# A change to a kernel

A Trainium2 kernel in Tile. Each change is traced through the code before it is run; then its result is given, and at the end why.

## The inputs

From the reference program:

~~~python
D_MODEL = 1024
BATCH = 1
SEQ = 256
DEPTH = 2
CHUNK = 64
N_MEM = 256
ROPE_THETA = 10000.0
LN_EPS = 1e-5
POOL_GROUPS = 4
POOL_GROUP_DIM = 128
POOL_WINDOWS = (2, 4, 8, 16)
POOL_WIDTH = POOL_GROUPS * POOL_GROUP_DIM
ATT_HEADS = 8
ATT_HEAD_DIM = 64
ATT_WIDTH = ATT_HEADS * ATT_HEAD_DIM
IDX_HEADS = 8
IDX_HEAD_DIM = 64
TOPK_MAX = 256
Q_BLOCK = 128
MEM_HEADS = 4
MEM_HEAD_DIM = 128
MEM_WIDTH = MEM_HEADS * MEM_HEAD_DIM
N_BRANCH = 3
BRANCH_WIDTH = 512
IN_WIDTHS = (POOL_WIDTH, ATT_WIDTH, ATT_WIDTH, ATT_WIDTH, IDX_HEADS * IDX_HEAD_DIM,
             IDX_HEAD_DIM, IDX_HEADS, MEM_WIDTH, N_BRANCH * D_MODEL)
D_IN = sum(IN_WIDTHS)
N_EXPERTS = 16
N_GROUPS = 4
EXPERTS_PER_GROUP = N_EXPERTS // N_GROUPS
TOP_K_EXPERTS = 2
GROUP_SCORE_TOPK = 2
D_EXPERT = 512
MOE_BLOCK = 128
DN_ALPHA = (2 * DEPTH) ** 0.25
DN_BETA = (8 * DEPTH) ** -0.25
kernel_name = 'hybrid_pool_dsa_mem_moe_deepnorm'
_drawn_inputs = setup_inputs
def setup_inputs(seed: int = 0) -> dict:
    key = jax.random.key(seed)
    ks = jax.random.split(key, 20)
    f32 = jnp.float32
    nrm = lambda k, shape, scale: jax.random.normal(k, shape, f32) * scale
    return {
        'x': nrm(ks[0], (BATCH, SEQ, D_MODEL), 1.0),
        'mem': nrm(ks[1], (BATCH, N_MEM, D_MODEL), 1.0),
        'positions': jnp.broadcast_to(jnp.arange(SEQ, dtype=jnp.int32)[None], (BATCH, SEQ)),
        'w_in': nrm(ks[2], (DEPTH, D_MODEL, D_IN), D_MODEL ** -0.5),
        'b_in': nrm(ks[3], (DEPTH, D_IN), 0.02),
        'pool_w': nrm(ks[4], (DEPTH, POOL_GROUPS, POOL_GROUP_DIM, POOL_GROUP_DIM), POOL_GROUP_DIM ** -0.5),
        'pool_scale': 1.0 + nrm(ks[5], (DEPTH, POOL_WIDTH), 0.02),
        'w_mem_kv': nrm(ks[6], (DEPTH, D_MODEL, 2 * MEM_WIDTH), D_MODEL ** -0.5),
        'w_br': nrm(ks[7], (DEPTH, N_BRANCH, BRANCH_WIDTH, D_MODEL), DN_BETA * BRANCH_WIDTH ** -0.5),
        'w_out': nrm(ks[8], (DEPTH, D_MODEL, D_MODEL), DN_BETA * D_MODEL ** -0.5),
        'ln1_g': 1.0 + nrm(ks[9], (DEPTH, D_MODEL), 0.02),
        'ln1_b': nrm(ks[10], (DEPTH, D_MODEL), 0.02),
        'w_router': nrm(ks[11], (D_MODEL, N_EXPERTS), D_MODEL ** -0.5),
        'router_bias': nrm(ks[12], (N_EXPERTS,), 0.01),
        'w1': nrm(ks[13], (DEPTH, N_EXPERTS, D_MODEL, D_EXPERT), D_MODEL ** -0.5),
        'w3': nrm(ks[14], (DEPTH, N_EXPERTS, D_MODEL, D_EXPERT), D_MODEL ** -0.5),
        'w2': nrm(ks[15], (DEPTH, N_EXPERTS, D_EXPERT, D_MODEL), DN_BETA * D_EXPERT ** -0.5),
        'ln2_g': 1.0 + nrm(ks[16], (DEPTH, D_MODEL), 0.02),
        'ln2_b': nrm(ks[17], (DEPTH, D_MODEL), 0.02),
    }
def setup_inputs(seed=0):
    import zlib
    import numpy as np
    out = dict(_drawn_inputs(seed))
    spreads = {}
    factors = {'b_in': 3.962, 'pool_scale': 6.046}
    for name, (base, spread) in spreads.items():
        noise = np.random.default_rng([zlib.crc32(name.encode()), seed]).standard_normal(out[name].shape)
        drawn = base * np.exp(spread * noise) if base else spread * noise
        out[name] = __import__('jax').numpy.asarray(drawn.astype(out[name].dtype))
    for name, factor in factors.items():
        out[name] = (out[name] * factor).astype(out[name].dtype)
    return out
~~~

## The kernel

This version passes the check below. Parts that the changes do not touch are left out, as marked.

~~~python
import math
from contextlib import ExitStack
import numpy as np
import concourse.bacc as _bacc
import concourse.bass as bass
import concourse.tile as tile
from concourse import mybir
from concourse.bass_utils import run_bass_kernel_spmd
F32 = mybir.dt.float32
F32R = mybir.dt.float32r
BF = mybir.dt.bfloat16
I32 = mybir.dt.int32
U32 = mybir.dt.uint32
AF = mybir.ActivationFunctionType
OP = mybir.AluOpType
AX = mybir.AxisListType
PSUM = bass.MemoryType.PSUM
D = 1024
T = 256
NL = 2
NE = 16
CAP = 64
ALPHA = float((2 * NL) ** 0.25)
EPS = 1e-5
WINDOWS = (2, 4, 8, 16)
LOOK = 2
BACK = 2.0
POLL = 2
GLIM = 2.6
VLIM = 1.0
TOL = 0.0
HOOK = None
C_ID, C_RK, C_I4, C_SGN, C_INVF, C_N = 0, 128, 192, 196, 197, 198
P_BC, P_PS, P_LN, P_RB, P_N = 0, 90, 98, 162, 178
L_WR, L_FIX, L_ONE, L_TRI, L_N = 0, 128, 192, 320, 448
B_IQ, B_Q, B_K, B_MQ, B_U, B_G, B_IKW, NB = 0, 4, 8, 12, 16, 20, 44, 45
class Clock:
    WAIT = 0.15
    SAME = {"P": 0.0, "V": 0.12, "A": 0.12, "G": 0.12}
    def __init__(self):
        self.c = {e: 0.0 for e in "PVAG"}
        self.w, self.r, self.banks, self.psum = {}, {}, {}, set()
    @staticmethod
    def _key(a):
        ap = a.ap
        lo = a.offset % ap[0][0]
        return a.tensor.name, lo, lo + sum((c - 1) * st for st, c in ap[1:]) + 1
    @staticmethod
    def _size(a):
        n = 1
        for _, c in a.ap[1:]:
            n *= c
        return n
    def when(self, a, e):
        n, lo, hi = self._key(a)
        return max([t + (self.WAIT if by != e else self.SAME[e]) for l, h, t, by in self.w.get(n, ()) if l < hi and lo < h], default=0.0)
    def now(self, e):
        return max(self.c[e], self.c["P"])
    def alloc(self, tag, bufs, t):
        b = self.banks.setdefault(tag, [None] * bufs)
        old = b[-bufs]
        n = t.tensor.name
        b.append(n)
        self.psum.add(n)
        self.w[n] = [(0, 1 << 20, self.r.get(old, 0.0), "")]
        return t
    def bank(self, tag, k):
        b = self.banks.get(tag)
        if b is None:
            return 0.0
        bufs = {"pj": 2, "at": 4, "tr": 2}[tag]
        return max(self.r.get(b[len(b) - bufs + i], 0.0) for i in range(k))
# ... lines 73 to 89 left out
    def add(self, e, outs, ins, kind):
        t = self.c[e]
        for a in ins + outs:
            t = max(t, self.when(a, e))
        t += self.cost(e, outs, ins, kind)
        self.c[e] = t
        for a in ins:
            n = a.tensor.name
            self.r[n] = max(self.r.get(n, 0.0), t)
        for a in outs:
            n, lo, hi = self._key(a)
            self.w[n] = [x for x in self.w.get(n, ()) if not (lo <= x[0] and x[1] <= hi)] + [(lo, hi, t, e)]
class Engine:
    def __init__(self, eng, key, clock):
        self.eng, self.key, self.clock = eng, key, clock
    def __getattr__(self, kind):
        f = getattr(self.eng, kind)
        def call(*args, **kw):
            aps = [a for a in args if hasattr(a, "tensor")]
            outs = [kw[k] for k in ("out", "accum_out") if k in kw]
            if "out" not in kw:
                outs.insert(0, aps.pop(0))
            ins = aps + [v for k, v in kw.items() if k not in ("out", "accum_out") and hasattr(v, "tensor")]
            self.clock.add(self.key, outs, ins, kind)
            r = f(*args, **kw)
            if HOOK is not None:
                HOOK(r, self.key, self.clock.c[self.key], outs[0].tensor.name)
            return r
        return call
def body(tc, out, xT, xtok, memT, pos, cst, par, lay, pw, vb, lnr, wi, wik, wm, wb, wo, w1, w3, w2):
# ... lines 120 to 122 left out
    V, S, G, PE = (Engine(e, k, clk) for e, k in ((nc.vector, "V"), (nc.scalar, "A"), (nc.gpsimd, "G"), (nc.tensor, "P")))
    ctx.enter_context(tc.manual_schedule())
    cp = ctx.enter_context(tc.tile_pool(name="cp", bufs=1))
    slots = ctx.enter_context(tc.tile_pool(name="slots", bufs=1))
    sm = ctx.enter_context(tc.tile_pool(name="sm", bufs=2))
    ps = ctx.enter_context(tc.tile_pool(name="ps", bufs=2, space=PSUM))
    def pj(name):
        return clk.alloc("pj", 2, ps.tile([128, 512], F32, name=name, tag="pj", bufs=2))
    def at(name):
        return clk.alloc("at", 4, ps.tile([128, 512], F32, name=name, tag="at", bufs=4))
    def tr(name):
        return clk.alloc("tr", 2, ps.tile([128, 512], F32, name=name, tag="tr", bufs=2))
    NH = 24
# ... lines 136 to 141 left out
    def take(name, shape, dt=F32):
        assert fl_, (name, sorted(held))
        h = fl_.pop(0)
        held[name] = h
        return slots.tile(shape, dt, name=name, tag=h)
    def again(slot, name, shape, dt=F32):
        return slots.tile(shape, dt, name=name, tag=held[slot])
    def pump():
        while nxt[0] < len(stream) and fl_ and len(live) < limit[0]:
            key, shape, src = stream[nxt[0]]
            t = take("ck_" + "_".join(map(str, key)), shape)
            if key == (NL - 1, "w2", NE // 2 - 1, 3):
                for n in range(2):
                    nc.sync.dma_start(t[:, 4 * n:4 * n + 4], src[:, 4 * n:4 * n + 4])
            else:
                nc.sync.dma_start(t, src)
            live[key] = t
            nxt[0] += 1
    def free(*names):
        for n in names:
            fl_.append(held.pop(n))
        pump()
    def ring(n):
        limit[0] = n
        pump()
    def get(*key):
        return live[key]
    def done(*key):
        live.pop(key)
        free("ck_" + "_".join(map(str, key)))
    def done_as(name, *key):
        live.pop(key)
        held[name] = held.pop("ck_" + "_".join(map(str, key)))
    def plan(l):
        def add(key, src, c):
            stream.append(((l,) + key, [128, src.shape[-1] // c, c], src.rearrange("p (k c) -> p k c", c=c)))
# ... lines 178 to 180 left out
        for nm in order:
# ... lines 182 to 204 left out
    C = cp.tile([128, C_N], F32, name="C")
    P = cp.tile([128, P_N], F32, name="P")
    xt = cp.tile([128, 2, D], F32, name="xt")
    ident = C[:, C_ID:C_ID + 128]
    tri = cp.tile([128, 128], BF, name="tri")
    ones = cp.tile([128, 128], BF, name="ones")
    half = cp.tile([128, 2], F32, name="half")
    gs8 = cp.tile([128, 2, 8], F32, name="gs8")
    Z = {}
    def bc1(a, n):
        return a.rearrange("p (o k) -> p o k", o=1).broadcast_to([128, n, a.shape[-1]])
    def bcl(a, n):
        return a.rearrange("p (k o) -> p k o", o=1).broadcast_to([128, a.shape[-1], n])
    def bias(l, b):
        return P[:, P_BC + l * NB + b:P_BC + l * NB + b + 1]
    def ln_col(l, w, k):
        o = P_LN + (l * 4 + w) * 8 + k
        return P[:, o:o + 1]
# ... lines 223 to 241 left out
    def chain(g):
        chains.append([g, None])
    def flag(*names):
        return False, lambda: all(n in flags for n in names)
    def rdy(*aps, bank=None, n=1, e="P"):
        return True, lambda: (all(clk.when(a, e) <= clk.now(e) + (e != "P") * TOL for a in aps)
                              and (bank is None or clk.bank(bank, n) + clk.WAIT <= clk.now(e)))
    deferred = []
    def run_deferred():
        while deferred:
            deferred.pop(0)()
    def unit(view, a, b, fn):
        queue.append((first.pop() if first else split(view, a, b), fn))
        run_deferred()
        if len(queue) > LOOK:
            step()
    def step():
        (h, lo), fn = queue.pop(0)
        fn(h, lo)
        run_chains()
    def flush():
        while queue:
            run_deferred()
            step()
        run_deferred()
    def settle(upto=None):
        while chains and upto not in flags:
            n = len(chains), clk.c["P"]
            run_chains()
            if (len(chains), clk.c["P"]) == n:
                k = [c[1] for c in chains]
                run_chains(True)
                if k == [c[1] for c in chains]:
                    assert queue
                    flush()
    def split_x(raw, nm):
        hi = take(nm + "_h", [128, 8, 256], F32R)
        lo = take(nm + "_l", [128, 8, 256], F32R)
        for q in range(4):
            qs = slice(2 * q, 2 * q + 2)
            S.copy(hi[:, qs], raw[:, qs])
            V.tensor_tensor(lo[:, qs], raw[:, qs], hi[:, qs].bitcast(F32), op=OP.subtract)
        return hi, lo
    nsplit = [0]
    nmm = [0]
    def split(view, a, b):
        t = again(f"sp{nsplit[0] % 3}", "wsp", [128, 2, 1024], F32R)
        hi = t[:, 0, 0:a * b].rearrange("p (a b) -> p a b", b=b)
        lo = t[:, 1, 0:a * b].rearrange("p (a b) -> p a b", b=b)
        S.copy(hi, view)
        nsplit[0] += 1
        fast = clk.c["G"] + 2.3 < clk.c["P"] + GLIM and clk.c["V"] > clk.c["P"] + VLIM
        (G if fast else V).tensor_tensor(lo, view, hi.bitcast(F32), op=OP.subtract)
        return hi, lo
    def mm3(p, ah, al, bh, bl, first, last):
        PE.matmul(p, ah, bh, start=first, stop=False)
        PE.matmul(p, ah, bl, start=False, stop=False)
        PE.matmul(p, al, bh, start=False, stop=last)
        nmm[0] += 1
        if not last and nmm[0] % POLL == 0:
            run_chains()
    def unit_cm(l, nm, i, c, x, evac, m=128, last=False):
        ck = get(l, nm, i)
        def fn(h, lo):
            p = pj(nm)[0:m, 0:256]
            for k in range(8):
                mm3(p, h[:, k], lo[:, k], x[0][:, k], x[1][:, k], k == 0, k == 7)
            evac(p)
        unit(ck[:, :, c * m:(c + 1) * m], 8, m, fn)
        if last:
            done(l, nm, i)
    def units_cm4(l, nm, x, evac, which=(0, 1)):
        for i in which:
            for c in range(2):
                def ev(p, b=2 * i + c):
                    evac(b, p)
                    if b == 3:
                        flags[nm] = 1
                unit_cm(l, nm, i, c, x, ev, last=c == 1)
    def units_tm(l, nm, x, evac):
        for hf in range(2):
            ck = get(l, nm, hf)
            box = []
            for u in range(2):
                def fn(h, lo, u=u, hf=hf, box=box):
                    if u == 0:
                        box.extend((at if hf else pj)(nm) for _ in range(2))
                    for i in range(2):
                        for kk in range(4):
# ... lines 331 to 338 left out
                unit(ck[:, 4 * u:4 * u + 4, :], 4, 256, fn)
            done(l, nm, hf)
    def swaps(s, t):
        for a, b in ((0, 32), (32, 0), (64, 96), (96, 64)):
            if a < 64:
                S.copy(s[a:a + 32], t[b:b + 32])
            else:
                V.tensor_copy(s[a:a + 32], t[b:b + 32])
                yield
    def rotate(t, s, nb):
        G.tensor_tensor(s, s, bc1(Z["sin"], nb), op=OP.mult)
        V.tensor_tensor(t, t, bc1(Z["cos"], nb), op=OP.mult)
        yield rdy(s, e="V")
        V.tensor_tensor(t, t, s, op=OP.add)
    def rstd_of(mv, meanwhile=None):
        ve = sm.tile([128, 2], F32, name="ve", tag="ve")
        y = sm.tile([128, 2], F32, name="yn", tag="yn")
        z = sm.tile([128, 2], F32, name="zn", tag="zn")
        V.tensor_scalar(ve, mv[:, :, 1], EPS, None, op0=OP.add)
        G.tensor_tensor(y, ve, half[:, 0:2], op=OP.pow)
        V.tensor_scalar(ve, mv[:, :, 1], EPS, -0.5, op0=OP.add, op1=OP.mult)
        if meanwhile is not None:
            meanwhile()
        V.tensor_tensor(z, y, y, op=OP.mult)
# ... lines 363 to 365 left out
    def load_gb(l, w):
        gb = take("gb", [128, 2, D])
        o = (l * 4 + w) * D
        nc.gpsimd.dma_start(gb, bass.AP(tensor=lnr.tensor, offset=lnr.offset + o, ap=[[0, 128], [D, 2], [1, D]]))
        return gb
    def row_pairs(nm, lhs, rhs, i):
        K = 128 * (i + 1)
        done_ = {}
        def box(h):
            if h % 4 == 0:
                for d in range(2):
                    done_[h + d] = at(nm).rearrange("p (a k) -> p a k", k=256)
                for hh in range(h, h + 4):
                    r = slice((hh % 2) * 64, (hh % 2) * 64 + 64)
                    PE.matmul(done_[h + hh % 2][:, (hh - h) // 2, 0:K], lhs[r, hh // 2, i * 128:(i + 1) * 128], rhs(r, hh),
                              start=True, stop=True)
            return done_[h]
        return box
    def spread(l, w, hf):
        p = tr("ln")
        for kk in range(4):
            PE.transpose(p[:, kk * 128:(kk + 1) * 128], ln_col(l, w, 4 * hf + kk).broadcast_to([128, 128]), ident)
        return p
    def warm(n):
        p = at("warm")
        for i in range(n):
            PE.matmul(p.rearrange("p (a b) -> p a b", b=128)[:, 0:2], ones, bc1(ones, 2), start=True, stop=True)
    def rope_tables(l):
        a2, a3 = Z["aux2"], Z["aux3"]
        cosT, sinT = a3[:, 0:256], a3[:, 256:512]
        Z["cos"], Z["sin"] = cosT, sinT
        posi, ang, n = a2[:, 0:256].bitcast(I32), a2[:, 256:512], a2[:, 512:768]
        (nc.gpsimd if l else nc.sync).dma_start(
            posi, bass.AP(tensor=pos.tensor, offset=pos.offset, ap=[[0, 128], [1, T]]))
        yield
# ... lines 401 to 408 left out
        for _ in range(3):
            m, e = math.frexp(rest)
            c = math.ldexp(math.floor(m * 256.0) / 256.0, e)
            terms.append(c)
            rest -= c
        terms.append(float(np.float32(rest)))
        magic = 1.5 * 2.0 ** 23
        for big in (2.0 ** 14, 1.0):
# ... lines 417 to 432 left out
    def begin_layer(l):
        if l:
            for i in range(3):
                held[f"sp{i}"] = fl_.pop(0)
        return {"mkv": take("mkv", [128, 2, 4, 256])}
    def begin_aux():
        for a in ("aux", "aux2", "aux3"):
            Z[a] = take(a, [128, 2048])
# ... lines 441 to 444 left out
    for hf in range(2):
# ... lines 446 to 452 left out
    for i in range(3):
        held[f"sp{i}"] = fl_.pop(0)
    ahead = begin_layer(0)
    begin_aux()
# ... lines 457 to 459 left out
    rc = cp.tile([128, 2], F32, name="rc")
# ... lines 461 to 469 left out
    x0 = [take("x_" + a, [128, 8, 256], F32R) for a in "hl"]
    w0 = again("sp0", "wsp", [128, 2, 8, 128], F32R)
    nsplit[0] = 1
    for hf in range(2):
        for q in range(2 * hf, 2 * hf + 2):
            qs = slice(2 * q, 2 * q + 2)
            S.copy(x0[0][:, qs], xraw[:, qs])
            V.tensor_tensor(x0[1][:, qs], xraw[:, qs], x0[0][:, qs].bitcast(F32), op=OP.subtract)
        ks = slice(4 * hf, 4 * hf + 4)
        S.copy(w0[:, 0, ks], ck[:, ks, 0:128])
        V.tensor_tensor(w0[:, 1, ks], ck[:, ks, 0:128], w0[:, 0, ks].bitcast(F32), op=OP.subtract)
    X = {"x": x0}
    free("xraw")
    first = [(w0[:, 0], w0[:, 1])]
    def load_layer(l, rope):
        chain(rope)
        if l == 0:
            yield True, lambda: clk.c["P"] > 12.0
        if l:
            yield flag("x")
            nc.gpsimd.dma_start(Z["aux2"][:, 1536:1536 + L_N], lay)
        nc.gpsimd.dma_start(Z["aux"][:, 1024:1536],
                            bass.AP(tensor=vb.tensor, offset=vb.offset + l * 512, ap=[[0, 128], [1, 512]]))
        nc.gpsimd.dma_start(Z["aux"][:, 1536:2048], pw[l])
        if l == 0:
            nc.gpsimd.dma_start(xt, xtok.rearrange("p (i d) -> p i d", d=D))
            V.tensor_copy(tri, Z["aux2"][:, 1536 + L_TRI:1536 + L_TRI + 128])
            flags["tri"] = 1
    def mk_units(l, mem, mkv, which=(0, 1)):
        units_cm4(l, "mk", mem, lambda c, p: S.copy(mkv[:, 0, c], p), which)
    for l in range(NL):
        E = ahead
        def mem_units():
            mem = E["mem"]
            mkv = E["mkv"]
            if l == 0:
                mk_units(l, mem, mkv)
            mvv = mkv[:, 1].rearrange("p (i a) t -> p i (a t)", i=2)
            units_tm(l, "mv", mem, lambda i, hf, p: S.copy(mvv[:, i, hf * 256:(hf + 1) * 256], p))
# ... lines 509 to 525 left out
        iw = sm.tile([128, 2, 8], F32, name="iw", tag="iw", bufs=1)
        bmask = [aux[:, 512 + 256 * i:768 + 256 * i] for i in range(2)]
        def c_index():
# ... lines 529 to 547 left out
            for i in range(2):
                K = 128 * (i + 1)
# ... lines 550 to 569 left out
                for r in range(8):
                    m8 = sm.tile([128, 8], F32, name="m8", tag="m8")
# ... lines 572 to 590 left out
        def c_att():
# ... lines 592 to 594 left out
            for i in range(2):
                K = 128 * (i + 1)
                nk = i + 1
                mx = sm.tile([128, 8], F32, name="mx", tag="mx")
                nm = sm.tile([128, 8], F32, name="nm", tag="nm")
                su = sm.tile([128, 8], F32, name="su", tag="su")
# ... lines 601 to 650 left out
        def c_mem():
# ... lines 652 to 660 left out
            for i in range(2):
                ts_ = slice(i * 128, (i + 1) * 128)
                mx = sm.tile([128, 4], F32, name="mmx", tag="mmx")
                nm = sm.tile([128, 4], F32, name="mnm", tag="mnm")
                su = sm.tile([128, 4], F32, name="msu", tag="msu")
# ... lines 666 to 739 left out
        wc = sm.tile([128, 32], F32, name="wc", tag="wc", bufs=1)
# ... lines 741 to 757 left out
        def ev_bias(t, b0):
            return lambda c, p: S.activation(t[:, c], p, AF.Identity, bias=bias(l, b0 + c))
        units_cm4(l, "iq", x, ev_bias(iq, B_IQ))
        def ev(p):
            S.activation(ikw, p, AF.Identity, bias=bias(l, B_IKW)[0:72])
            flags["ikw"] = 1
# ... lines 764 to 784 left out
        def gate(n, c):
            b = 3 * c + n
            return gt[b // 8][:, b % 8]
# ... lines 788 to 808 left out
                    def ev(p, n=n, c=2 * cp_ + c):
                        raw = "att" not in flags or "memo" not in flags
                        S.activation(gate(n, c), p, AF.Identity if raw else AF.Sigmoid, bias=bias(l, B_G + 8 * n + c))
                        if raw:
                            raws.append(3 * c + n)
# ... lines 814 to 816 left out
        def begin_wb():
            free("x_h", "x_l", "aux", "aux3")
            mg.append(take("mg_0", [128, 2, 4, 256], F32R))
            ring(13)
# ... lines 821 to 824 left out
            def wb_mm(h, lo, n, k0):
                p = (pj("wb") if n < 2 else tr("wb"))[:, 0:256]
                for k in range(4):
                    mm3(p, h[:, k0 + k], lo[:, k0 + k], brs[n][:, 0, k], brs[n][:, 1, k], k == 0, k == 3)
                return p
# ... lines 830 to 853 left out
                def fin():
                    h, lo = mg[c // 4][:, 0, c % 4], mg[c // 4][:, 1, c % 4]
                    S.copy(h, m)
                    V.tensor_tensor(lo, m, h.bitcast(F32), op=OP.subtract)
# ... lines 858 to 861 left out
        st = sm.tile([128, 2, 4, 6], F32, name="st", tag="st")
# ... lines 863 to 915 left out
        mv = sm.tile([128, 2, 2], F32, name="mvar", tag="mvar")
        for i in range(2):
            V.bn_aggr(mv[:, i], st[:, i])
        nm = sm.tile([128, 2], F32, name="nmean", tag="mnm")
        nb = sm.tile([128, 2], F32, name="nb", tag="msu")
        lt = sm.tile([128, 2, 16], F32, name="lt", tag="r_lt", bufs=1)
        def centred():
            V.tensor_scalar(nm, mv[:, :, 0], -1.0, None, op0=OP.mult)
            for i in range(2):
                V.scalar_tensor_tensor(lt[:, i], wc[:, 0:16], nm[:, i:i + 1], lg[i], op0=OP.mult, op1=OP.add)
# ... lines 926 to 928 left out
        def rt(shape, name, dt=F32):
            return sm.tile(shape, dt, name=name, tag="r_" + name, bufs=1)
# ... lines 931 to 933 left out
        V.tensor_tensor(nb, nm, y, op=OP.mult)
# ... lines 935 to 973 left out
        V.tensor_scalar(mb, val, float(np.float32(2.0e38)), None, op0=OP.is_equal)
        rk = tr("rk")
        PE.matmul(rk[:, 0:16], tri, mb[:, 0], start=True, stop=True)
        PE.matmul(rk[:, 16:32], ones, mb[:, 0], start=True, stop=False)
# ... lines 978 to 983 left out
        XG = [take("xg", [128, 8, 256])]
# ... lines 985 to 988 left out
        PT, PQ = {}, {}
        ppt = [sm.tile([128, 2, 256], F32R, name="Pq", tag="pq", bufs=1)]
        def slot():
            ppt.append(ppt.pop(0))
            return ppt[-1]
        def onehot(qd):
            Pq = PQ[qd] = slot()
            for i in range(2):
                V.tensor_tensor(Pq[:, i].rearrange("p (e r) -> p e r", r=64), bc1(C[:, C_RK:C_RK + 64], 4),
                                bcl(rkm[:, i, 4 * qd:4 * qd + 4], 64), op=OP.is_equal)
        def gather(qd, c0=0, c1=8):
            Pq = PQ[qd]
            if qd == 1:
                XG[0] = again("xg", "xg", [128, 8, 256])
            xg = XG[0]
            for c in range(c0, c1):
                o = (tr if c % 2 == 0 else at)("gx")[:, 0:256]
                for i in range(2):
                    for hl in range(2):
                        PE.matmul(o, nh[hl][:, i, c * 128:(c + 1) * 128], Pq[:, i],
                                  start=i == 0 and hl == 0, stop=i == 1 and hl == 1)
                if (c < 4 if qd == 0 else c % 2 == 0):
                    S.activation(xg[:, c], o, AF.Identity, bias=ln_col(l, 1, c), scale=ln_col(l, 0, c))
                else:
                    V.tensor_scalar(xg[:, c], o, ln_col(l, 0, c), ln_col(l, 1, c), op0=OP.mult, op1=OP.add)
        def gates_moe():
            tmp = rt([128, 2, 16], "tmp")
            V.tensor_tensor(tmp, mb, sco, op=OP.mult)
            ws = rt([128, 2], "ws")
            V.tensor_reduce(ws, tmp, axis=AX.X, op=OP.add)
            V.reciprocal(ws, ws)
            V.tensor_tensor(Gt, tmp, bcl(ws, 16), op=OP.mult)
            V.scalar_tensor_tensor(Go, rkv[:, 0:2], float(CAP), Gt, op0=OP.is_ge, op1=OP.mult)
            cm = rt([128, 1], "cm")
            V.tensor_reduce(cm, rkv[:, 2], axis=AX.X, op=OP.max)
            V.tensor_scalar(fl, cm[0:1], float(CAP), None, op0=OP.is_gt)
        def placement(qd):
            Pq = PQ.pop(qd)
            p = tr("gs")
            for jj in range(2):
                for i in range(2):
                    PE.matmul(p[:, jj * 16:(jj + 1) * 16], Pq[:, i, jj * 128:(jj + 1) * 128].bitcast(F32), Gt[:, i],
                              start=i == 0, stop=i == 1)
            for jj in range(2):
                j = 2 * qd + jj
                V.tensor_copy(gsl[0:64, j:j + 1], p[0:64, jj * 16 + 2 * j:jj * 16 + 2 * j + 1])
                V.tensor_copy(gsl[64:128, j:j + 1], p[64:128, jj * 16 + 2 * j + 1:jj * 16 + 2 * j + 2])
            p = tr("pt")
            for jj in range(2):
                for i in range(2):
                    PE.transpose(p[:, jj * 256 + i * 128:jj * 256 + (i + 1) * 128],
                                 Pq[:, i, jj * 128:(jj + 1) * 128].bitcast(F32), ident)
            t = slot()
            V.tensor_copy(t, p.rearrange("p (j t) -> p j t", t=256))
            PT[qd] = t
        def overflow():
            v_ = nc.values_load(fl[0:1, 0:1], min_val=0, max_val=1)
            with tc.If(v_ > 0):
                xo = again("xg", "xo", [128, 8, 256])
                for k in range(8):
                    p = tr("oxt")
                    for i in range(2):
                        PE.matmul(p[:, i * 128:(i + 1) * 128], nh[0][:, i, k * 128:(k + 1) * 128].bitcast(F32),
                                  ident, start=True, stop=False)
                        PE.matmul(p[:, i * 128:(i + 1) * 128], nh[1][:, i, k * 128:(k + 1) * 128].bitcast(F32),
                                  ident, start=False, stop=True)
                    V.tensor_scalar(xo[:, k], p[:, 0:256], ln_col(l, 0, k), ln_col(l, 1, k), op0=OP.mult, op1=OP.add)
                for e in range(NE):
                    yo = [at("yo") for _ in range(4)]
                    for f in range(4):
                        wt = again("hs", "wt", [128, 2, 8, 128])
                        fs = slice(f * 128, (f + 1) * 128)
                        j, a = e // 2, e % 2
                        for i, w in enumerate((w1, w3)):
                            nc.gpsimd.dma_start(wt[:, i].rearrange("p (q k) c -> p q k c", k=2),
                                              w[l, j].rearrange("p (q e k c) -> p q e k c", q=4, e=2, k=2)[:, :, a, :, fs])
                        ph = [tr("oh1"), tr("oh3")]
                        for w in range(2):
                            for k in range(8):
                                PE.matmul(ph[w][:, 0:256], wt[:, w, k], xo[:, k], start=k == 0, stop=k == 7)
                        w2t = again("hs", "w2t", [128, 1280])
                        ht = w2t[:, 1024:1280]
                        S.activation(ht, ph[0][:, 0:256], AF.Silu)
                        V.tensor_tensor(ht, ht, ph[1][:, 0:256], op=OP.mult)
                        o = 2048 * f + 1024 * a
                        parts = [(0, o, 1024)]
                        if j == NE // 2 - 1:
                            parts = [(0, 2048 * (f // 2) + 1024 * a + 512 * (f % 2), 512)]
                            if l + 1 < NL:
                                parts += [(256 * q, 2048 * q + 1024 * a + 256 * f, 256) for q in (2, 3)]
                            else:
                                parts += [(512, 4096 + 1024 * a + 256 * f, 256)]
                                parts += [(768 + 128 * n, 6144 + 1024 * n + 512 * a + 128 * f, 128) for n in range(2)]
                        for d, o, n in parts:
                            nc.gpsimd.dma_start(w2t[:, d:d + n], w2[l, j, :, o:o + n])
                        for i in range(2):
                            for hf in range(2):
                                PE.matmul(yo[2 * i + hf], ht[:, i * 128:(i + 1) * 128], w2t[:, hf * 512:(hf + 1) * 512],
                                          start=f == 0, stop=f == 3)
                    for i in range(2):
                        for hf in range(2):
                            xs = xt[:, i, hf * 512:(hf + 1) * 512]
                            V.scalar_tensor_tensor(xs, yo[2 * i + hf], Go[:, i, e:e + 1], xs, op0=OP.mult, op1=OP.add)
        st2 = sm.tile([128, 2, 4, 6], F32, name="st2", tag="st")
        def combine_part(j, yt, a, b, bank=tr):
            o = a if j == NE // 2 - 1 else 0
            for i in range(2):
                p = bank("cb")[:, 0:b - a]
                sel = PT[j // 2][:, j % 2, i * 128:(i + 1) * 128]
                if yt.dtype == F32:
                    PE.matmul(p, sel.bitcast(F32), yt[:, 0, a:b], start=True, stop=True)
                else:
                    for hl in range(2):
                        PE.matmul(p, sel, yt[:, hl, o:o + b - a], start=hl == 0, stop=hl == 1)
                xs = xt[:, i, a:b]
                if j == 0:
                    V.scalar_tensor_tensor(xs, xs, ALPHA, p, op0=OP.mult, op1=OP.add)
                else:
                    V.tensor_tensor(xs, xs, p, op=OP.add)
        def scaled(j, yt, p, a, b):
            S.activation(yt[:, 0, a:b], p, AF.Copy, scale=gsl[:, j:j + 1])
            if yt.dtype == F32R:
                V.scalar_tensor_tensor(yt[:, 1, a:b], p, gsl[:, j:j + 1], yt[:, 0, a:b].bitcast(F32),
                                       op0=OP.mult, op1=OP.subtract)
        def stats(a, b):
            for q in range(a // 256, b // 256):
                for i in range(2):
                    V.bn_stats(st2[:, i, q], xt[:, i, q * 256:q * 256 + 256])
        def early_mem(j):
            return j == NE // 2 - 1 and l + 1 < NL
        onehot(0)
        for i in range(2):
            V.tensor_scalar(xt[:, i, 512:], xt[:, i, 512:], mv[:, i, 0:1], y[:, i:i + 1], op0=OP.subtract, op1=OP.mult)
# ... lines 1122 to 1124 left out
        ring(NH if l + 1 == NL else NH - 3)
        prev = None
        for j in range(NE // 2):
            qd, jj = j // 2, j % 2
            if early_mem(j):
                ring(8)
                mem_hl = split_x(get(l + 1, "memraw", 0), "mem")
                done(l + 1, "memraw", 0)
            if j == NE // 2 - 2:
                if l + 1 == NL:
                    held["gb"] = held.pop("nh_h")
                else:
                    free("nh_h")
                free("nh_l")
            tail = l + 1 == NL and j == NE // 2 - 1
            hp = {}
            early = early_mem(j)
            for nm in ("w1", "w3"):
                p = at("h" + nm)
                if early and nm == "w3":
                    ahead = begin_layer(l + 1)
                    ahead["mem"] = mem_hl
                    mk_units(l + 1, mem_hl, ahead["mkv"], (0,))
                for q in range(4):
                    for kk in range(2):
                        k = 2 * q + kk
                        for a in range(2):
                            o = jj * 128 + a * 64
                            PE.matmul(p[a * 64:(a + 1) * 64], XG[0][:, k, o:o + 64], get(l, nm, j, q)[:, 2 * a + kk],
                                      start=k == 0, stop=k == 7)
                    if j == 0 and q == 3:
                        done_as("hs" if nm == "w1" else "yt", l, nm, j, q)
                        if nm == "w3":
                            yt = again("yt", "yt", [128, 4, 512], F32R)
                            ppt.extend(yt[:, i].rearrange("p (i t) -> p i t", t=256) for i in (2, 3))
                            ppt.append(ppt.pop(0))
                    else:
                        done(l, nm, j, q)
                    if early and nm == "w3" and q % 2:
                        step()
                    if j == 0 and nm == "w1" and q == 1:
                        gather(0, 4, 8)
                        gates_moe()
                hp[nm] = p
                if nm == "w1":
                    hs = again("hs", "hs", [128, 2, 512])
                    sil, hid = hs[:, 0], hs[:, 1]
                    S.activation(sil, p, AF.Silu)
                    if prev is not None:
                        combine_part(prev[0], yt, 0, 512)
                        scaled(prev[0], yt, prev[1], 0, 512)
            V.tensor_tensor(sil, sil, hp["w3"], op=OP.mult)
            if prev is None:
                placement(0)
            def affine(hf):
                g_, b_ = spread(l, 0, hf), spread(l, 1, hf)
                for i in range(2):
                    xs = xt[:, i, hf * 512:hf * 512 + 512]
                    V.tensor_tensor(xs, xs, g_, op=OP.mult)
                    V.tensor_tensor(xs, xs, b_, op=OP.add)
            def rest():
                if jj == 0 and j:
                    placement(qd)
                if j == 0:
                    affine(0)
                if prev is not None:
                    combine_part(prev[0], yt, 512, 1024, at)
                if jj == 0 and qd < 3:
                    onehot(qd + 1)
                if jj == 1 and 0 < qd < 3:
                    gather(qd + 1)
            if early:
                rest()
            if j == NE // 2 - 1:
                free("xg")
                if early:
                    begin_aux()
                    rope = rope_tables(l + 1)
                    next(rope)
                    chain(load_layer(l + 1, rope))
                    mk_units(l + 1, mem_hl, ahead["mkv"], (1,))
            p = at("ht")
            for f in range(4):
                PE.transpose(p[:, f * 128:(f + 1) * 128], sil[:, f * 128:(f + 1) * 128], ident)
            S.copy(hid, p)
            if not early:
                rest()
            hT = hid.rearrange("p (f s) -> p f s", s=128)
            if j == NE // 2 - 1:
                y7 = take("yt7", [128, 2, D], F32 if tail else F32R)
            if j == 0:
                ring(NH if l + 1 == NL else NH - 5)
            if j < NE // 2 - 1:
                yp = [pj("y"), pj("y")]
                for f in range(4):
                    for hf in range(2):
                        for a in range(2):
                            PE.matmul(yp[hf][a * 64:(a + 1) * 64], hT[:, f, a * 64:(a + 1) * 64],
                                      get(l, "w2", j, f)[:, a, hf * 512:(hf + 1) * 512], start=f == 0, stop=f == 3)
                    done(l, "w2", j, f)
                scaled(j, yt, yp[0], 0, 512)
                if j == 0:
                    affine(1)
                if j == 1:
                    overflow()
                    gather(1)
                prev = (j, yp[1])
                if "gb" in held:
                    gb = again("gb", "gb", [128, 2, D])
                    for w in range(2):
                        for hf in range(2):
                            S.copy(gb[:, w, hf * 512:hf * 512 + 512], spread(l, 2 + w, hf))
                continue
            pieces = [(0, 512), (512, 768)] + ([(768, 896), (896, 1024)] if tail else [(768, 1024)])
            for n, (lo_, hi_) in enumerate(pieces):
                p = (at if n >= 2 else pj)("y")[:, 0:hi_ - lo_]
                for f in range(4):
                    q = f // 2 if n == 0 else min(n, 2) + 1
                    for a in range(2):
                        w = get(l, "w2", j, q)
                        if n == 0:
                            w = w[:, 4 * a + 2 * (f % 2):4 * a + 2 * (f % 2) + 2].rearrange("p k c -> p (k c)")
                        elif hi_ - lo_ == 128:
                            w = w[:, 4 * (n - 2) + 2 * a + f // 2, 128 * (f % 2):128 * (f % 2) + 128]
                        else:
                            w = w[:, 4 * a + f]
                        PE.matmul(p[a * 64:(a + 1) * 64], hT[:, f, a * 64:(a + 1) * 64], w, start=f == 0, stop=f == 3)
                    if f % 2 == 1 and n == 0 or f == 3 and n and hi_ % 256 == 0:
                        done(l, "w2", j, q)
                scaled(j, y7, p, lo_, hi_)
                if n == 1:
                    combine_part(j, y7, 0, 512)
                    stats(0, 512)
                if n == 2 and tail:
                    combine_part(j, y7, 512, 768)
                    stats(512, 768)
        free("hs")
        if l + 1 == NL:
            free("yt")
        mv2 = sm.tile([128, 2, 2], F32, name="mvar2", tag="mvar")
        nb2 = sm.tile([128, 2], F32, name="nb2", tag="msu")
        last = NE // 2 - 1
        def finish_stats():
            for i in range(2):
                V.bn_aggr(mv2[:, i], st2[:, i])
            y2 = rstd_of(mv2)
            V.scalar_tensor_tensor(nb2, mv2[:, :, 0], -1.0, y2, op0=OP.mult, op1=OP.mult)
            return y2
        if l + 1 < NL:
            def next_x(l=l, y7=y7):
                for q in (2, 3):
                    yield rdy(y7[:, 1, q * 256:q * 256 + 256], bank="tr", n=2)
                    combine_part(last, y7, q * 256, q * 256 + 256)
                    stats(q * 256, q * 256 + 256)
                free("yt7", "yt")
                gb = load_gb(l, 2)
                y2 = finish_stats()
                yield rdy(y2)
# ... lines 1283 to 1287 left out
                def parts(k):
                    qs = slice(k - 1, k + 1)
                    S.copy(hi[:, qs], xr[:, qs])
                    V.tensor_tensor(lo[:, qs], xr[:, qs], hi[:, qs].bitcast(F32), op=OP.subtract)
                for k2 in range(4):
                    yield rdy(xt, bank="at")
                    p = at("xtr").rearrange("p (k t) -> p k t", t=256)
                    for kk in range(2):
                        for i in range(2):
# ... lines 1297 to 1307 left out
                for i in range(2):
                    for o, op in ((0, OP.mult), (1, OP.add)):
                        yield True, lambda t=clk.c["P"] + 9.0: clk.c["P"] >= t
                        G.tensor_tensor(xt[:, i], xt[:, i], gb[:, o], op=op)
                free("gb")
            chain(next_x())
        else:
            combine_part(last, y7, 768, 896)
            combine_part(last, y7, 896, 1024, at)
            stats(768, 1024)
            y2 = finish_stats()
            def block(i, hf):
                return xt[:, i, hf * 512:hf * 512 + 512], gb[:, 0, hf * 512:hf * 512 + 512], gb[:, 1, hf * 512:hf * 512 + 512]
            def store(i, hf):
                nc.sync.dma_start(out[0, i * 128:(i + 1) * 128, hf * 512:(hf + 1) * 512], block(i, hf)[0])
# ... lines 1323 to 1325 left out
            for i, hf, e in ((0, 0, None), (1, 0, G), (0, 1, V), (1, 1, V)):
                xs, g_, b_ = block(i, hf)
                if e is None:
                    V.scalar_tensor_tensor(xs, xs, mv2[:, i, 0:1], g_, op0=OP.subtract, op1=OP.mult)
                    V.scalar_tensor_tensor(xs, xs, y2[:, i:i + 1], b_, op0=OP.mult, op1=OP.add)
                else:
                    e.tensor_tensor(xs, xs, g_, op=OP.mult)
                    e.tensor_tensor(xs, xs, b_, op=OP.add)
            for i, hf in ((0, 0), (0, 1), (1, 0), (1, 1)):
                store(i, hf)
    ctx.close()
def constants():
    c = np.zeros((128, C_N), np.float32)
    p = np.arange(128)
    c[:, C_ID:C_ID + 128] = np.eye(128)
    c[:, C_RK:C_RK + 64] = np.arange(64) - 1024
    c[:, C_I4:C_I4 + 4] = np.arange(4)
    c[:, C_SGN] = np.where(p % 64 < 32, -1.0, 1.0)
    inv = (10000.0 ** (-np.arange(32) / 32.0)).astype(np.float32)
    c[:, C_INVF] = inv[p % 32]
    return c
def layer_constants(w_router):
    c = np.zeros((128, L_N), np.float32)
    p = np.arange(128)
    c[:, L_WR:L_WR + 128] = kmajor(w_router)
    t = np.arange(16)
    for g, w in enumerate(WINDOWS):
        c[:, L_FIX + 16 * g:L_FIX + 16 * g + 16] = (np.float32(w) / np.minimum(t + 1, w).astype(np.float32))
    c[:, L_ONE:L_ONE + 128] = 1.0
    c[:, L_TRI:L_TRI + 128] = p[:, None] < p[None, :]
    return c
def kmajor(w):
    return np.ascontiguousarray(w.reshape(-1, 128, w.shape[-1]).transpose(1, 0, 2)).reshape(128, -1)
def kernel(x, mem, positions, w_in, b_in, pool_w, pool_scale, w_mem_kv, w_br, w_out, ln1_g, ln1_b,
           w_router, router_bias, w1, w3, w2, ln2_g, ln2_b):
    A = lambda a: np.asarray(a)
    x, mem, w_in, b_in = A(x), A(mem), A(w_in), A(b_in)
    w_mem_kv, w_br, w_out, w1, w3, w2 = A(w_mem_kv), A(w_br), A(w_out), A(w1), A(w3), A(w2)
# ... lines 1364 to 1405 left out
    aps = {n: nc.dram_tensor(n, a.shape, mybir.dt.from_np(a.dtype), kind="ExternalInput").ap() for n, a in arr.items()}
    o = nc.dram_tensor("out_0_dram", (1, T, D), F32, kind="ExternalOutput").ap()
# ... lines 1408 to 1412 left out
~~~

## The check

Each version is built for the chip and then run in the instruction-level simulator with its race detector on. The run must end, and the outputs must be finite and agree with the reference within bounds. A version can fail by a data race, a semaphore race, a deadlock, NaN or inf, wrong values, a read of memory that it has not written, or a refusal by the build. The simulator fills memory that was never written with NaN and refuses most reads of bytes that still belong to an earlier tile. Tile gives a tile its slot at its first write; tiles of one tag take their slots in the order in which the code first writes them, while other ready work may be reordered; a deadlock over slots is found when the kernel is built.

## Change 1, to the kernel above

~~~diff
--- before.py
+++ after.py
@@ -381,8 +381,8 @@
                               start=True, stop=True)
             return done_[h]
         return box
-    def spread(l, w, hf):
-        p = tr("ln")
+    def spread(l, w, hf, bank):
+        p = bank("ln")
         for kk in range(4):
             PE.transpose(p[:, kk * 128:(kk + 1) * 128], ln_col(l, w, 4 * hf + kk).broadcast_to([128, 128]), ident)
         return p
@@ -1152,12 +1152,8 @@
                             o = jj * 128 + a * 64
                             PE.matmul(p[a * 64:(a + 1) * 64], XG[0][:, k, o:o + 64], get(l, nm, j, q)[:, 2 * a + kk],
                                       start=k == 0, stop=k == 7)
-                    if j == 0 and q == 3:
-                        done_as("hs" if nm == "w1" else "yt", l, nm, j, q)
-                        if nm == "w3":
-                            yt = again("yt", "yt", [128, 4, 512], F32R)
-                            ppt.extend(yt[:, i].rearrange("p (i t) -> p i t", t=256) for i in (2, 3))
-                            ppt.append(ppt.pop(0))
+                    if j == 0 and nm == "w1" and q == 3:
+                        done_as("hs", l, nm, j, q)
                     else:
                         done(l, nm, j, q)
                     if early and nm == "w3" and q % 2:
@@ -1174,10 +1170,10 @@
                         combine_part(prev[0], yt, 0, 512)
                         scaled(prev[0], yt, prev[1], 0, 512)
             V.tensor_tensor(sil, sil, hp["w3"], op=OP.mult)
-            if prev is None:
-                placement(0)
-            def affine(hf):
-                g_, b_ = spread(l, 0, hf), spread(l, 1, hf)
+            if prev is not None:
+                combine_part(prev[0], yt, 512, 1024, at)
+            def affine(hf, bank=tr):
+                g_, b_ = spread(l, 0, hf, bank), spread(l, 1, hf, bank)
                 for i in range(2):
                     xs = xt[:, i, hf * 512:hf * 512 + 512]
                     V.tensor_tensor(xs, xs, g_, op=OP.mult)
@@ -1186,10 +1182,8 @@
                 if jj == 0 and j:
                     placement(qd)
                 if j == 0:
-                    affine(0)
-                if prev is not None:
-                    combine_part(prev[0], yt, 512, 1024, at)
-                if jj == 0 and qd < 3:
+                    affine(1, at)
+                elif jj == 0 and qd < 3:
                     onehot(qd + 1)
                 if jj == 1 and 0 < qd < 3:
                     gather(qd + 1)
@@ -1203,6 +1197,8 @@
                     next(rope)
                     chain(load_layer(l + 1, rope))
                     mk_units(l + 1, mem_hl, ahead["mkv"], (1,))
+            if j == 0:
+                affine(0)
             p = at("ht")
             for f in range(4):
                 PE.transpose(p[:, f * 128:(f + 1) * 128], sil[:, f * 128:(f + 1) * 128], ident)
@@ -1221,10 +1217,17 @@
                         for a in range(2):
                             PE.matmul(yp[hf][a * 64:(a + 1) * 64], hT[:, f, a * 64:(a + 1) * 64],
                                       get(l, "w2", j, f)[:, a, hf * 512:(hf + 1) * 512], start=f == 0, stop=f == 3)
-                    done(l, "w2", j, f)
+                    if j == 0 and f == 3:
+                        done_as("yt", l, "w2", j, f)
+                        yt = again("yt", "yt", [128, 4, 512], F32R)
+                        ppt.extend(yt[:, i].rearrange("p (i t) -> p i t", t=256) for i in (2, 3))
+                        ppt.append(ppt.pop(0))
+                    else:
+                        done(l, "w2", j, f)
                 scaled(j, yt, yp[0], 0, 512)
                 if j == 0:
-                    affine(1)
+                    placement(0)
+                    onehot(1)
                 if j == 1:
                     overflow()
                     gather(1)
@@ -1233,7 +1236,7 @@
                     gb = again("gb", "gb", [128, 2, D])
                     for w in range(2):
                         for hf in range(2):
-                            S.copy(gb[:, w, hf * 512:hf * 512 + 512], spread(l, 2 + w, hf))
+                            S.copy(gb[:, w, hf * 512:hf * 512 + 512], spread(l, 2 + w, hf, tr))
                 continue
             pieces = [(0, 512), (512, 768)] + ([(768, 896), (896, 1024)] if tail else [(768, 1024)])
             for n, (lo_, hi_) in enumerate(pieces):
~~~

### Trace

1. Hunks in order.
- H1: `spread` takes a `bank` argument, `tr` (2 slots) or `at` (4 slots).
- H2: at j=0, q=3 only w1's slot is kept, as "hs". w3's slot is freed. The `yt` and `ppt` setup leaves this place.
- H3: `placement(0)` is removed from after the sil multiply. `combine_part(prev[0], yt, 512, 1024, at)` moves there. `affine` gets `bank`.
- H4: `rest()` runs `affine(1, at)` at j=0, and `onehot(qd + 1)` becomes an `elif`.
- H5: `affine(0)` on `tr` runs before `p = at("ht")` at j=0.
- H6: `yt` takes the slot of w2 chunk (0,3). `placement(0)` and `onehot(1)` replace `affine(1)`.
- H7: the `gb` spread passes `tr`.

2. Calls of `spread`. The three printed calls all pass `bank`. A further call in the left-out lines cannot be seen.

3. The `ppt` rotation. Name A the `pq` tile, B `yt[:, 2]` and C `yt[:, 3]`.
- `onehot(0)` before the loop: the list is [A], so PQ0=A.
- j=0, f=3: extend gives [A,B,C], and the rotation gives [B,C,A].
- `placement(0)` reads A and writes PT0=B. `onehot(1)` writes PQ1=C, leaving [A,B,C].
- j=1: `gather(1)` reads C.
- j=2 `rest`: `placement(1)` gives PT1=A, and `onehot(2)` writes B. PT0=B is last read by the combines of pair 1, both now before `rest` in j=2.
- j=3: `gather(2)` reads B.
- j=4: PT2=C and PQ3=A. PT1=A was last read by the combines of pair 3, earlier in j=4.
- j=6: `placement(3)` reads A and writes PT3=B.
- `onehot` is called once each for qd 0, 1, 2 and 3, so the `elif` drops none. Every slot is rewritten after its last reader.

4. Who writes `gsl[:, j]` before `scaled` reads it? The printed writes of `gsl` are the two copies in `placement`: `V.tensor_copy(gsl[0:64, j:j + 1], ...)` and `V.tensor_copy(gsl[64:128, j:j + 1], ...)`, for j = 2qd and 2qd+1.
- The reader is `S.activation(yt[:, 0, a:b], p, AF.Copy, scale=gsl[:, j:j + 1])`, followed by `V.scalar_tensor_tensor(yt[:, 1, a:b], p, gsl[:, j:j + 1], ...)`.
- Before the change, `placement(0)` ran at `prev is None`, ahead of the w2 matmuls and of `scaled(0, ...)`.
- After the change, j=0 reads `scaled(j, yt, yp[0], 0, 512)` first and `if j == 0: placement(0)` second.
- So in layer 0, column 0 of `gsl` is read by ScalarE and VectorE before any printed write. Tile tracks dependencies in program order, so the copy in `placement(0)` waits for these reads and cannot run ahead of them.
- For j=2, 4 and 6, `rest()` calls `placement(qd)` before the w2 matmuls, so those columns are written in time. Column 1 is written at j=0 and read at j=1. The second half of pair 0, `scaled(prev[0], yt, prev[1], 0, 512)` at j=1, also follows `placement(0)`.
- The allocation of `gsl` is in left-out lines.
- On the printed lines, the scale for the first half of pair 0 comes from bytes that the tile has never written.

5. What follows from step 4. No earlier printed instruction touches `gsl`, so this read is the first access to the tile, and the tile gets its slot only at its first write. The read meets unwritten memory or bytes of an earlier tile. If it ran and returned NaN, `yt[:, 0, 0:512]` would be NaN on all 128 partitions. At j=1, `combine_part(0, yt, 0, 512)` contracts those partitions against PT0, and 0×NaN spreads NaN into `xt[:, i, 0:512]`, then through `bn_stats` into every output. The bad read itself comes first.

6. The moved `combine_part(prev[0], yt, 512, 1024, at)`. For j<7, `o = a if j == NE // 2 - 1 else 0` gives o=0, so it reads `yt[:, hl, 0:512]`. That range was written by `scaled(prev[0], yt, prev[1], 0, 512)` in the w1 pass of the same trip, after the first-half combine read it. The next write is `scaled(j, yt, yp[0], 0, 512)`, still later. The order holds.

7. `at` slots with the moved combine, at j=1. hw1, hw3, cb and cb fill the four slots. hw1 is released by `S.activation(sil, p, AF.Silu)` and hw3 by `V.tensor_tensor(sil, sil, hp["w3"], ...)`. Both readers come earlier in the program, so "ht" finds a free slot. At j=7 of layer 0 (`early`), `mk_units` uses `pj`, and the `at` count is unchanged. No cycle appears.

8. `affine(1, at)` at j=0. The order is hw1, the `gx` tiles for c=5 and 7, hw3, ht, then two "ln" tiles. Each reuses a slot whose reader comes earlier in the program. VectorE reads one PSUM input per instruction, `xs` from SBUF with `g_` from PSUM, which is legal. The four transposes fill disjoint 128-column ranges without accumulation. `affine(0)` on `tr` takes both slots after the `gx` tiles are evacuated.

9. Order on `xt`. Both affines run in j=0, after the normalisation before the loop. They precede the `ALPHA` combine at j=1 and `overflow()` at the end of j=1. `overflow` still follows both combines of pair 0. Values on this path are unchanged.

10. The `yt` slot. `done_as("yt", l, "w2", j, f)` follows the f=3 matmuls that read that chunk. `again("yt", ...)` makes a tile of [128, 4, 512] at 4 bytes, 8192 bytes per partition. The w2 chunk is indexed as [128, 2, 1024], also 8192 bytes. Its first write, in `scaled`, waits for the release of the chunk, whose readers are the earlier matmuls. w3 chunk (0,3) returns to `fl_` through `done`, so the count of held slots is the same by the end of j=0. `free("yt")` still finds its name.

11. Removed waits. The old `placement(0)` ordered the `gsl` writes ahead of `scaled(0, ...)`, and that edge is the one lost. Its read of `Gt` still follows `gates_moe()` at q=1 of the w1 pass.

12. Weighing. Slot rotation, PSUM slots, `xt` order and space all close. The one fault is certain on every schedule: in layer 0 at j=0, `scaled` reads `gsl[:, 0:1]` before `placement(0)` writes it. NaN in the output would come only downstream of that read. The forecast is a failure by a read of memory never written, with NaN the next most likely form.

Verdict before the run: it reads memory that it has not written, or goes out of bounds (chance of passing: 4 in 100).

### Result

The version read memory that it had not written, or went out of bounds.

~~~text
RuntimeError: Attempt to read data for sbuf tensor gsl_3195 (id: 236) accessed memory that's uninitialized
~~~

## Trying a fix

Step 4 already found it: `gsl_3195` in the message is the `gsl` tile whose column 0 `scaled(j, yt, yp[0], 0, 512)` takes as its scale at j=0. The repair must run `placement(0)` first, yet after `yt` joins `ppt`, hence between the w2 loop and `scaled`.

~~~diff
--- before.py
+++ after.py
@@ -1225,7 +1225,8 @@
                     else:
                         done(l, "w2", j, f)
+                if j == 0:
+                    placement(0)
                 scaled(j, yt, yp[0], 0, 512)
                 if j == 0:
-                    placement(0)
                     onehot(1)
                 if j == 1:
~~~

Both columns of `gsl` for pair block 0 are now written before any `scaled` reads them. The rotation stays A, B, C, since `placement(0)` still precedes `onehot(1)`. The first write into `yt` becomes the copy into `yt[:, 2]`, which waits for the last w2 matmuls on that slot. `gs` and `pt` reuse the two `tr` slots after `affine(0)` has read them. The remaining risk is a second fault in left-out lines, such as another `spread` call. Chance of passing: 88 in 100.

The patched version passed the check.

The pass confirms the cure, with `placement(0)` and `onehot(1)` still after the w2 matmuls as the change wanted; the patched version was not run on a chip. It gives up having all of `placement(0)` after `scaled(0)`: its transposes and the copy into `slot()` now come first too, though the scale needs only `gsl`. No run tested the other hunks alone. The "must" of the try was too strong: only the two `gsl` copies and the matmuls into the `gs` tile that feed them have to come before `scaled(0)`. They do not call `slot()`, so they could also stand ahead of the w2 loop, after `gates_moe()`, before `yt` joins `ppt`.

## Why change 1 failed

The deciding rule comes from the code and the check: a column that ScalarE or VectorE takes as a scale must be written, in program order, before it is read. In the original kernel `if prev is None: placement(0)` stood ahead of the w2 matmuls and protected the read.

A chip would be harmed too (not run): columns 0:512 of pair 0's expert output would be scaled by whatever bytes stood there rather than by the gates.

The trace in hindsight. Step 4 decided it, and step 5's open choice is settled as uninitialized memory, met before any NaN could spread.

Both steps rested on left-out lines holding no write of that column, which the message bears out. Step 2 could not see left-out calls of `spread`; the build went through. Step 10 inferred the w2 chunk's 8192 bytes from its indexing, since `plan` is partly left out. The patched version keeps the `slot()` order of step 3 and the `yt` slot of step 10, but the first write of `yt` is now the copy in `placement(0)`, no longer `scaled`. The moved combine of step 6 is unchanged, and the pass fits these closings. The trace named no second fault, and the run showed none.

To carry over. When a helper call is moved later, list every tile it writes, side outputs such as `gsl` included, and check that on every trip each read that needs those values still follows the moved call.
